# A change to a kernel

A Trainium2 kernel in raw Bass. Each change is traced through the code before it is run; then its result is given, and at the end why.

## The inputs

From the reference program:

~~~python
D_MODEL = 2048
BATCH = 1
SEQ = 256
DEPTH = 2
DEC_BATCH = 8
DEC_SEQ = 1
PAST_LEN = 2048
PAGE_SIZE = 128
N_EVEN = (DEPTH + 1) // 2
N_ODD = DEPTH // 2
HEAD_DIM = 128
H_A = D_MODEL // (2 * HEAD_DIM)
DK_A = HEAD_DIM
DV_A = HEAD_DIM
H_B = D_MODEL // (2 * HEAD_DIM)
DH_B = HEAD_DIM
MOBA_BLOCK = 256
MOBA_TOPK = 3
MOBA_QCHUNK = 16
ROT_DIM = DH_B // 4
ROPE_THETA = 500000.0
H_C = 8
DK_C = D_MODEL // H_C
DV_C = D_MODEL // H_C
RET_THETA = 10000.0
SCAN_CHUNK = 64
D_FF = 256 * ((8 * D_MODEL // 3 + 255) // 256)
CONV_W = 3
EPS = 1e-6
A_W = H_A * DK_A
B_W = H_B * DH_B
EVEN_IN = 4 * A_W + 3 * B_W
ODD_IN = 2 * H_C * DK_C + 2 * H_C * DV_C
PAGES_PER_BLOCK = MOBA_BLOCK // PAGE_SIZE
kernel_name = 'hgrn2_moba_retention_convffn_step'
_drawn_inputs = setup_inputs
def setup_inputs(seed: int = 0) -> dict:
    key = jax.random.key(seed)
    ks = jax.random.split(key, 24)
    f32 = jnp.float32
    n_pages = PAST_LEN // PAGE_SIZE
    used = DEC_BATCH * n_pages
    n_pool = used + max(1, used // 4)
    def nrm(k, shape, s):
        return jax.random.normal(k, shape, f32) * s
    perm = jax.random.permutation(ks[0], n_pool)
    page_table = perm[:used].reshape(DEC_BATCH, n_pages).astype(jnp.int32)
    return {
        'x_prompt': nrm(ks[1], (BATCH, SEQ, D_MODEL), 1.0),
        'x_sample': nrm(ks[2], (DEC_BATCH, DEC_SEQ, D_MODEL), 1.0),
        'cache_k': nrm(ks[3], (N_EVEN, n_pool, PAGE_SIZE, H_B, DH_B), 1.0),
        'cache_v': nrm(ks[4], (N_EVEN, n_pool, PAGE_SIZE, H_B, DH_B), 1.0),
        'page_table': page_table,
        'state_hgrn': nrm(ks[5], (N_EVEN, DEC_BATCH, H_A, DK_A, DV_A), 0.5),
        'state_ret': nrm(ks[6], (N_ODD, DEC_BATCH, H_C, DK_C, DV_C), 1.0),
        'state_conv': nrm(ks[7], (DEPTH, DEC_BATCH, CONV_W - 1, D_FF), 1.0),
        'norm_mix': 1.0 + nrm(ks[8], (DEPTH, D_MODEL), 0.05),
        'norm_ffn': 1.0 + nrm(ks[9], (DEPTH, D_MODEL), 0.05),
        'norm_final': 1.0 + nrm(ks[10], (D_MODEL,), 0.05),
        'w_in_even': nrm(ks[11], (N_EVEN, D_MODEL, EVEN_IN), D_MODEL ** -0.5),
        'w_out_even': nrm(ks[12], (N_EVEN, A_W + B_W, D_MODEL), (A_W + B_W) ** -0.5),
        'gn_hgrn': 1.0 + nrm(ks[13], (N_EVEN, A_W), 0.05),
        'lb_hgrn': nrm(ks[14], (N_EVEN, A_W), 0.5),
        'w_in_odd': nrm(ks[15], (N_ODD, D_MODEL, ODD_IN), D_MODEL ** -0.5),
        'w_out_odd': nrm(ks[16], (N_ODD, H_C * DV_C, D_MODEL), (H_C * DV_C) ** -0.5),
        'gn_ret': 1.0 + nrm(ks[17], (N_ODD, H_C * DV_C), 0.05),
        'w_ffn_in': nrm(ks[18], (DEPTH, D_MODEL, 2 * D_FF), D_MODEL ** -0.5),
        'conv_w': nrm(ks[19], (DEPTH, CONV_W, D_FF), CONV_W ** -0.5),
        'conv_b': nrm(ks[20], (DEPTH, D_FF), 0.01),
        'w_ffn_out': nrm(ks[21], (DEPTH, D_FF, D_MODEL), D_FF ** -0.5),
    }
def setup_inputs(seed=0):
    import zlib
    import numpy as np
    out = dict(_drawn_inputs(seed))
    spreads = {}
    factors = {'conv_b': 7.269}
    for name, (base, spread) in spreads.items():
        noise = np.random.default_rng([zlib.crc32(name.encode()), seed]).standard_normal(out[name].shape)
        drawn = base * np.exp(spread * noise) if base else spread * noise
        out[name] = jnp.asarray(drawn.astype(out[name].dtype))
    for name, factor in factors.items():
        out[name] = (out[name] * factor).astype(out[name].dtype)
    return out
~~~

## The kernel

This version passes the check below. Parts that the changes do not touch are left out, as marked.

~~~python
from contextlib import ExitStack
import numpy as np
import concourse.bass as bass
from concourse import mybir
F32 = mybir.dt.float32
F32R = mybir.dt.float32r
I32 = mybir.dt.int32
ALU = mybir.AluOpType
ACT = mybir.ActivationFunctionType
AX_X = mybir.AxisListType.X
P = 128
SEQ, DEC = 256, 8
TOK = SEQ + DEC
# ... lines 14 to 16 left out
HEADS = 8
PAGES = 16
PAGE = 128
BLOCKS = 8
TOPK = 3
# ... lines 22 to 28 left out
BIG = 1e30
CHUNKS = (16, 16, 12)
PAD = 2
VSLOTS = 7
WHOLE = (1, 5)
CONV_COLS = PAD + SEQ + 3 * DEC
CONV_OUT = CONV_COLS - 2
V_MIX0, V_FFN0, V_MIX1, V_FFN1, V_FINAL = (MT * n for n in range(5))
V_GNH = 5 * MT
# ... lines 38 to 44 stand in the diff
ZO = ZH * HEADS
ZQKV = Z_G
SLOT = ((1, Z_Q), (1, Z_Q + 1), (1, Z_K), (1, Z_K + 1), (0, Z_G), (0, Z_G + 1), (1, Z_V), (1, Z_V + 1))
class Steps:
    def __init__(self, sem, names):
        self.sem, self.names, self.K = sem, list(names), len(names)
        self.index = {n: k + 1 for k, n in enumerate(self.names)}
        assert len(self.index) == self.K
        self.next = 0
    def start(self, engine):
        engine.sem_inc(self.sem, 1)
    def one(self, name):
        assert self.names[self.next % self.K] == name, (self.names[self.next % self.K], name)
        self.next += 1
        return 1
    def at(self, name, turn=0):
        return turn * self.K + (1 + self.index[name])
    def before(self, turn):
        return turn * self.K + 1
class Phase:
    def __init__(self, kind, weights, first, tiles, ktu, src, t0):
        self.kind, self.w, self.first, self.n, self.ktu, self.src, self.t0 = kind, weights, first, tiles, ktu, src, t0
# ... lines 67 to 69 left out
def hybrid_step(nc, x_in, vecs, conv_state, w_even_in, w_even_out, w_odd_in, w_odd_out, w_f0_in, w_f0_o0, w_f0_o1,
# ... lines 71 to 74 left out
    with ctx:
        def sb(name, shape, dt=F32, stack=ctx):
            return stack.enter_context(nc.sbuf_tensor(name, shape, dt))
        def sem(name):
            return ctx.enter_context(nc.semaphore(name))
# ... lines 80 to 91 left out
        with ExitStack() as part:
# ... lines 93 to 96 left out
            vtok = sb("vtok", [P, 2, P], F32, part)
            blk = sb("blk", [P, 2 * P], F32, part)
            mx2 = sb("mx2", [P, 2], F32, part)
            nmx = sb("nmx", [P, 2], F32, part)
# ... lines 101 to 109 stand in the diff
        vec = sb("vec", [P, V_ALL])
        with ExitStack() as part:
            v_spare0 = sb("v_spare0", [P, HEADS * P], F32, part)
# ... lines 113 to 119 left out
        ones = sb("ones", [P, P])
        ident = sb("ident", [P, P])
        with ExitStack() as part:
# ... lines 123 to 129 stand in the diff
            ropeb = se("ropeb", [32, 2, TOK])
            rt = se("rt", [32, 2, TOK])
            perm = se("perm", [32, 32])
            eye8 = se("eye8", [8, 8])
            eye = se("eye", [P, 8, 8])
            pt = se("pt", [1, DEC * PAGES], I32)
            own = se("own", [P, DEC, HEADS])
            po = se("po", [P, DEC, HEADS])
            qk = se("qk", [P, HEADS, DEC])
            mxt = se("mxt", [P, DEC, HEADS])
            mxa = se("mxa", [P, DEC, HEADS])
            mx64 = se("mx64", [64, 1])
# ... lines 142 to 148 stand in the diff
                kring = sb("kring", [P, 4, HEADS * P], F32, sub)
# ... lines 150 to 219 left out
        st = [ctx.enter_context(nc.psum_tensor(f"stream{n}", [P, 512], F32)) for n in range(2)]
# ... lines 221 to 225 left out
        E_IN = add("z_even", w_even_in, 0, ZE, 4, hA)
# ... lines 227 to 249 left out
        hi_done, lo_done, unit_used, tile_free = sem("hi_done"), sem("lo_done"), sem("unit_used"), sem("tile_free")
# ... lines 251 to 262 left out
        RV = Steps(sem("rope_vector"), ["cos", "sin", "add"])
        q8_turned, q8_saved, q_picked, q_spread, q_copied = sem("q8_turned"), sem("q8_saved"), sem("q_picked"), sem("q_spread"), sem("q_copied")
        pt_landed = sem("pt_landed")
        k_landed = [sem(f"k_landed{n}") for n in range(4)]
        k_used, s_saved = sem("k_used"), sem("s_saved")
        kv_stored = sem("kv_stored")
        BV = Steps(sem("attn_vector"), ["masked", "max0", "max1", "negmax", "recip", "p0", "p1", "o_lo"])
        BA = Steps(sem("attn_scalar"), ["exp0", "exp1", "v_rows", "pT", "o_hi"])
        BP = Steps(sem("attn_tensor"), ["scores", "v_turned", "p_turned", "o"])
        GV = Steps(sem("hgrn_gates_vector"),
                   ["ls", "mxf", "cum", "c", "dk"] + [f"d{l}{s}" for l in range(LEVELS) for s in "lr"] + ["qe"])
        GA = Steps(sem("hgrn_gates_scalar"), ["abs", "exp", "ln", "ka", "fg", "dke", "levels"])
        gates_squashed = sem("gates_squashed")
        HV = Steps(sem("hgrn_vector"),
                   ["qdec", "vm", "qm"] + [f"{w}{c}" for c in range(2) for w in ("pra", "prb", "fold_a", "fold_b", "att")] + [ "s1", "s2", "s3", "s4"] + [f"sn{b}" for b in range(DEC)] + ["var", "n1", "n2", "rstd", "og", "gated", "o_lo"])
        HA = Steps(sem("hgrn_scalar"),
                   ["v_rows", "k_rows", "kv8", "ebl", "eb", "so8", "o_p", "o_s", "square", "lnv", "rough", "o_hi"])
# ... lines 280 to 294 stand in the diff
                   + ["att", "k0", "k1", "qm", "vm", "s0_0", "s0_1", "s0_2", "s0_3", "s1_0", "s1_1", "s1_2", "s1_3",
                      "mean", "oc", "var", "n1", "n2", "rstd", "og", "gated", "o_lo"])
        QA = Steps(sem("ret_scalar"), ["v_rows", "kv0", "kv1", "kv2", "kv3", "o_p", "sfin", "ro0", "ro1", "ro2", "ro3", "o_s", "square", "silu", "lnv", "rough", "o_hi"])
        QP = Steps(sem("ret_tensor"), ["v_turned", "att", "k_turned", "t8", "o", "sfin", "kv0_0", "kv0_1", "kv0_2", "kv0_3",
# ... lines 299 to 301 left out
        XV, NFA = Steps(sem("final_sum"), ["sum"]), sem("final_square")
        consts = [(ident[:, :], c_ident), (eye8[:, :], c_eye8), (eye[:, :, :], c_eye), (cau[:, :], c_causal),
# ... lines 304 to 310 stand in the diff
            return vec[:, bass.ds(t, 1)]
        def v_slot(n):
            n = n % VSLOTS
            return vring[:, n, :] if n < VSLOTS - 2 else (v_spare0, v_spare1)[n - VSLOTS + 2][:, :]
# ... lines 315 to 317 left out
        def _(sp):
            sp.dma_start(vec[:, :], vecs).then_inc(vec_landed, 16)
            for c in range(4):
                sp.dma_start(x[:, 4 * c:4 * c + 4, :], x_in[:, 4 * c:4 * c + 4, :]).then_inc(x_landed[c], 16)
            def hgrn_states():
                sp.wait_ge(lo_done, 4 * ZE)
# ... lines 324 to 343 left out
            def load_pair(p, i, at=None):
                for half in range(4):
                    n = p.ktu * P
                    row = (i * 2 + p.first if at is None else at) + half // 2
                    if not (isinstance(i, int) and p is phases[0] and i == 0):
                        row = row if isinstance(i, int) else sp.snap(row)
                        sp.wait_ge(lo_done, i * 8 + (p.u0 + 2 * half + 2 - SLOTS))
                        if p is E_OUT and isinstance(i, int):
                            raw_released(half)
                    src = p.w[bass.ds(row, 1), half % 2, :, :].rearrange("o p (s n) -> p (o s) n", s=2)
                    sp.dma_start(raw[:, 2 * half:2 * half + 2, 0:n], src).then_inc(raw_landed[half], 16)
            for p in phases:
# ... lines 356 to 360 left out
                if p is O_IN:
                    for i in range(ZQKV // 2):
                        load_pair(p, i)
                    with sp.Fori(0, HEADS - 1) as h:
# ... lines 365 to 370 stand in the diff
            for c in range(4):
                sp.wait_ge(y_ready, 4 * c + 4)
                sp.dma_start(y_out[:, 4 * c:4 * c + 4, :], x[:, 4 * c:4 * c + 4, :]).then_inc(y_stored, 16)
            sp.wait_ge(y_stored, 64)
        @block.tensor
        def _(pe):
            mm, tr = nc.tensor.matmul, nc.tensor.transpose
            for steps in (BP, HP, SP_, QP):
                steps.start(pe)
            def stream_tile(p, i, j, last_k=None, whole=False, between={}):
                bank = st[j][:, 0:TOK]
                if not (isinstance(i, int) and p.t0 + 2 * i + j < 2):
                    pe.wait_ge(tile_free, 2 * i + (p.t0 + j - 1))
                for k in range(4):
                    pe.wait_ge(lo_done, 8 * i + (p.u0 + 4 * j + k + 1))
                    for q in range(p.ktu):
                        kt, c = k * p.ktu + q, slice(q * P, (q + 1) * P)
                        hi, lo = whi[:, 4 * j + k, c], wlo[:, 4 * j + k, c]
                        first, last = kt == 0, kt == 4 * p.ktu - 1
                        if p is E_IN and isinstance(i, int) and i == 0 and j == 0:
                            pe.wait_ge(first_lo, kt + 1)
                        if last_k is not None and last:
                            pe.wait_ge(NV.sem, NV.at("lo", MT * last_k - 1))
                        if whole:
                            ins = mm(bank, wgain[:, 4 * j + k, c], x[:, kt, :], start=first, stop=last)
                            continue
                        mm(bank, hi, p.src[0][:, kt, :], start=first, stop=False)
                        mm(bank, hi, p.src[1][:, kt, :], start=False, stop=False)
                        ins = mm(bank, lo, p.src[0][:, kt, :], start=False, stop=last)
                    ins.then_inc(unit_used, 1)
                    if k in between:
                        between[k]()
# ... lines 403 to 420 left out
            def swap_halves(t):
                pe.wait_ge(tile_free, t + 1)
                if t >= 4:
                    pe.wait_ge(RV.sem, RV.at("sin", t - 4))
                mm(m[t % 4][0:32, 0:TOK], perm[:, :], ze[0:32, t, :], start=True, stop=True).then_inc(RP, 1)
# ... lines 426 to 448 left out
            def value_pages(b, first, last):
                if first == 0:
                    pe.wait_ge(pb_ready, b + 1)
                    if b:
                        pe.wait_ge(om_ready, 4 * b)
                for g in range(first, last):
                    n = PAGES * b + g
                    pe.wait_ge(v_landed[n % VSLOTS], 16 * (n // VSLOTS + 1))
                    for j in range(4):
                        ins = mm(st[0][32 * j:32 * j + 8, 0:2 * P], Pb[:, g * HEADS:(g + 1) * HEADS], v_slot(n)[:, j * 2 * P:(j + 1) * 2 * P],
                                 start=(g == 0), stop=(g == PAGES - 1), tile_position=(0, 32 * j))
                    ins.then_inc(v_used, 1)
            def value_columns(b):
# ... lines 462 to 464 left out
                for h in range(HEADS):
                    ins = mm(m[5][:, SEQ + h:SEQ + h + 1], om[:, h * P:(h + 1) * P], ones[32:40, 0:1], start=(h == 0), stop=(h == HEADS - 1),
                             skip_group_check=True)
# ... lines 468 to 474 stand in the diff
                ins.then_inc(HP.sem, HP.one("v_turned"))
                for c in range(2):
                    ins = tr(m[2][:, (2 + c) * P:(3 + c) * P], kd[par][:, c * P:(c + 1) * P], ident[:, :])
# ... lines 478 to 481 left out
                tr(m[5][0:8, P:2 * P], ze[:, Z_IA + h, SEQ:TOK], ident[:, :]).then_inc(HP.sem, HP.one("t8"))
                pe.wait_ge(GV.sem, GV.before(h + 1))
                for c, banks in enumerate(((0, 1), (3, 4))):
                    for l in range(LEVELS + 1):
                        s = slice(c * P, (c + 1) * P)
                        k_, q_ = (EL[:, l, s], QE[:, l, s]) if l < LEVELS else (ka[par][:, s], ze[:, Z_QA + h, s])
# ... lines 488 to 495 stand in the diff
                    r = slice((c % 2) * CHUNK, (c % 2 + 1) * CHUNK)
                    ins = mm(m[4 - c % 2][:, (c // 2) * P:(c // 2 + 1) * P], hk[r, c // 2, :], hv[r, c // 2, :], start=(c < 2),
                             stop=(c >= NCH - 2), skip_group_check=True)
# ... lines 499 to 511 left out
                value_pages(h, 10, 12)
                pe.wait_ge(HV.sem, HV.at(f"sn{DEC - 1}", h))
                for b in range(DEC):
                    ins = mm(m[3][0:8, 0:P], qm[:, b, :], S0[:, b, :], start=(b == 0), stop=(b == DEC - 1))
                ins.then_inc(HP.sem, HP.one("so"))
                attention_weights(h)
                pe.wait_ge(HA.sem, HA.at("so8", h))
                mm(m[4][:, 0:8], so8[:, :], ident[0:8, 0:8], start=True, stop=True).then_inc(HP.sem, HP.one("so_turned"))
                value_pages(h, 12, 16)
                pe.wait_ge(HA.sem, HA.at("square", h))
                mm(m[0][:, 0:TOK], ones[:, :], t1[:, :], start=True, stop=True).then_inc(HP.sem, HP.one("ssum"))
                attention_out(h)
                value_columns(h)
            def retention_stage(h, par, stage):
                z = ZH * par
                if stage == 0:
                    pe.wait_ge(QV.sem, QV.before(h))
                    pe.wait_ge(tile_free, ZH * h + (O_IN.t0 + ZQKV))
# ... lines 530 to 574 left out
                elif stage == 5:
                    pe.wait_ge(QA.sem, QA.at("ro3", h))
                    for e in range(2):
                        ins = mm(m[0][:, e * 8:(e + 1) * 8], ro4[:, e * P:(e + 1) * P], eye4[:, :], start=(e == 0), stop=(e == 1),
                                 skip_group_check=True)
# ... lines 580 to 609 left out
            def turn_queries():
                pe.wait_ge(RV.sem, RV.before(HEADS))
# ... lines 612 to 621 left out
            stream_tile(E_IN, 1, 0, between={1: lambda: swap_halves(0)})
            for t in range(3, HEADS):
# ... lines 624 to 656 stand in the diff
            pe.wait_ge(BA.sem, BA.before(HEADS))
            pe.wait_ge(HV.sem, HV.before(HEADS))
            pe.wait_ge(HA.sem, HA.before(HEADS))
            pe.wait_ge(TV.sem, TV.before(1))
# ... lines 661 to 703 left out
        def _(act):
# ... lines 705 to 786 left out
            def hgrn_gates(h, piece):
                par = h % 2
                if piece == 0:
                    act.wait_ge(GV.sem, GV.before(h))
                    A(g1[:, :], ze[:, Z_FA + h, :], ACT.Abs).then_inc(GA.sem, GA.one("abs"))
                    act.wait_ge(GA.sem, GA.at("abs", h))
                    A(g2[:, :], g1[:, :], ACT.Exp, scale=-1.0).then_inc(GA.sem, GA.one("exp"))
                    act.wait_ge(GA.sem, GA.at("exp", h))
                    A(g1[:, :], g2[:, :], ACT.Ln, bias=1.0).then_inc(GA.sem, GA.one("ln"))
                elif piece == 1:
                    act.wait_ge(GV.sem, GV.at("mxf", h))
                    A(ka[par][:, :], g2[:, :], ACT.Exp, scale=-1.0).then_inc(GA.sem, GA.one("ka"))
                    A(fg[par][:, :], lsg[:, SEQ:TOK], ACT.Exp).then_inc(GA.sem, GA.one("fg"))
                else:
                    act.wait_ge(GV.sem, GV.at("dk", h))
                    A(kd[par][:, :], kd[par][:, :], ACT.Exp).then_inc(GA.sem, GA.one("dke"))
                    act.wait_ge(GV.sem, GV.at(f"d{LEVELS - 1}r", h))
                    A(EL[:, :, :], EL[:, :, :], ACT.Exp).then_inc(GA.sem, GA.one("levels"))
# ... lines 805 to 811 stand in the diff
                A(hv[:, :, :], m[2][:, 0:SEQ].rearrange("p (s e) -> p s e", s=2), ACT.Copy).then_inc(HA.sem, HA.one("v_rows"))
                A(hk[:, :, :], m[2][:, SEQ:2 * SEQ].rearrange("p (s e) -> p s e", s=2), ACT.Copy).then_inc(HA.sem, HA.one("k_rows"))
                act.wait_ge(HP.sem, HP.at("t8", h))
                A(kv8[:, :], m[5][0:8, 0:2 * P], ACT.Copy).then_inc(HA.sem, HA.one("kv8"))
# ... lines 816 to 914 left out
            def copy_query(b):
# ... lines 916 to 920 left out
                ins.then_inc(q_copied, 1)
# ... lines 922 to 931 left out
            for b in range(DEC - 1):
# ... lines 933 to 938 stand in the diff
                            hi_tile(E_IN, b * 3 + (5 + c), j)
                copy_query(b + 1)
# ... lines 941 to 968 stand in the diff
            for j in range(2):
# ... lines 970 to 1015 left out
        def _(dve):
# ... lines 1017 to 1036 left out
                    .then_inc(NV.sem, NV.one("lo"))
                dve.wait_ge(NA.sem, t * 2 + NA.at("square", MT * (n - 1)))
                dve.wait_ge(NV.sem, t * 2 + NV.at("lo", MT * (n - 1)))
                v.tensor_tensor(acc[:, :], acc[:, :], sq[:, :], ALU.add).then_inc(NV.sem, NV.one("sum"))
# ... lines 1041 to 1068 left out
                        v.tensor_tensor(acc[:, :], acc[:, :], sq[:, :], ALU.add).then_inc(XV.sem, XV.one("sum"))
# ... lines 1070 to 1121 left out
            def rope(t):
                z_ = ze[0:32, t, :]
                dve.wait_ge(RP, t + 1)
                dve.wait_ge(RV.sem, RV.before(t))
                v.tensor_tensor(rt[:, 0, :], z_, ropeb[:, 0, :], ALU.mult).then_inc(RV.sem, RV.one("cos"))
                v.tensor_tensor(rt[:, 1, :], m[t % 4][0:32, 0:TOK], ropeb[:, 1, :], ALU.mult).then_inc(RV.sem, RV.one("sin"))
                dve.wait_ge(RV.sem, RV.at("sin", t))
                v.tensor_tensor(z_, rt[:, 0, :], rt[:, 1, :], ALU.add).then_inc(RV.sem, RV.one("add"))
            def score_page(b, g):
                dve.wait_ge(k_landed[g % 4], 64 * b + 16 * (g // 4 + 1))
                for h in range(HEADS):
                    kk = kring[:, g % 4, h * P:(h + 1) * P]
                    ins = v.tensor_tensor_reduce(kk, kk, qbc[:, b % 2, h * P:(h + 1) * P], 1.0, 0.0, ALU.mult, ALU.add,
                                                 Sb[:, g, h:h + 1])
# ... lines 1136 to 1143 stand in the diff
                v.tensor_tensor(sm[:, :], st[1][:, 0:384], cau[:, :], ALU.add).then_inc(BV.sem, BV.one("masked"))
                dve.wait_ge(BV.sem, BV.at("masked", h))
                for k, (a, b) in enumerate(((0, P), (P, 384))):
                    v.tensor_reduce(mx2[:, k:k + 1], sm[:, a:b], AX_X, ALU.max).then_inc(BV.sem, BV.one(f"max{k}"))
# ... lines 1148 to 1159 left out
            def hgrn_gates(h, piece):
# ... lines 1161 to 1190 left out
            def hgrn_head(h):
# ... lines 1192 to 1198 left out
                for c, (b0, b1) in enumerate(((m[0], m[1]), (m[3], m[4]))):
# ... lines 1200 to 1209 left out
                    v.tensor_tensor(pr[:, 0:2, :], pr[:, 0:2, :], pr[:, 2:4, :], ALU.add).then_inc(HV.sem, HV.one(f"fold_b{c}"))
# ... lines 1211 to 1216 stand in the diff
                dve.wait_ge(HP.sem, HP.at("U", h))
# ... lines 1218 to 1229 left out
                        .then_inc(HV.sem, HV.one(f"sn{b}"))
                attention_scale(h)
# ... lines 1232 to 1237 stand in the diff
                    v.tensor_tensor(om[:, j * 2 * P:(j + 1) * 2 * P], st[0][32 * j:32 * j + 8, 0:2 * P], blk[32 * j:32 * j + 8, :], ALU.mult)\
# ... lines 1239 to 1249 left out
                v.tensor_tensor(t2[:, :], t1[:, :], ze[:, Z_GA + h, :], ALU.mult).then_inc(HV.sem, HV.one("gated"))
                attention_out(h)
# ... lines 1252 to 1315 stand in the diff
                    for w, first, dst, s in (("q", z + Z_Q, qr, 1.0), ("k", z + Z_K, kr, RK ** -0.5)):
                        x1, x2 = zo[:, first, :], zo[:, first + 1, :]
                        if w == "q":
# ... lines 1319 to 1321 left out
                            dve.wait_ge(tile_free, ZH * h + (O_IN.t0 + ZQKV))
# ... lines 1323 to 1367 left out
                elif stage == 7:
# ... lines 1369 to 1375 left out
                    dve.wait_ge(QA.sem, QA.at("o_hi", h))
# ... lines 1377 to 1382 stand in the diff
                                       in1=hA[0][:, t, :].bitcast(F32), op0=ALU.mult, op1=ALU.subtract).then_inc(first_lo, 1)
                if t == 3:
                    lo_tile(E_IN, 0, 0)
# ... lines 1386 to 1396 left out
            share = (3, 3, 3, 3, 2, 2)
            for b in range(DEC - 1):
                g = 0
                dve.wait_ge(q_copied, b + 1)
                for n, k in enumerate(share):
                    if n in WHOLE:
                        pass_tile(E_IN, b * 3 + (5 + n // 2), n % 2)
# ... lines 1404 to 1409 stand in the diff
                save_scores(b)
            dve.wait_ge(q_copied, DEC)
            for n in range(4):
                lo_tile(E_IN, 26 + n // 2, n % 2)
                evac(E_IN, 25 + n // 2, n % 2)
                for g in range(4 * n, 4 * n + 4):
# ... lines 1416 to 1434 stand in the diff
            dve.wait_ge(HP.sem, HP.before(HEADS))
# ... lines 1436 to 1446 stand in the diff
            dve.wait_ge(kv_stored, 32)
# ... lines 1448 to 1468 left out
            def project(h, par, s):
                last = isinstance(h, int) and h == HEADS - 1
# ... lines 1471 to 1516 left out
        def _(pool):
            pool.dma_start(pt[:, :], page_table).then_inc(pt_landed, 16)
            pool.wait_ge(pt_landed, 16)
            def load_page(cache, ring, b, g, landed, used, first):
                page = pool.snap(pool.value_load(pt[0:1, bass.ds(b * PAGES + g, 1)], min_val=0, max_val=cache.shape[0] - 1))
                if not first:
                    pool.wait_ge(used, b * PAGES + (g - 3))
                pool.dma_start(ring[:, g % 4, :], cache[bass.ds(page, 1), :, :].rearrange("o t n -> t (o n)"))\
                    .then_inc(landed[g % 4], 16)
            for g in range(PAGES):
                load_page(cache_k, kring, 0, g, k_landed, k_used, g < 4)
# ... lines 1528 to 1546 stand in the diff
                    .then_inc(v_landed[n % VSLOTS], 16)
            pool.wait_ge(TV.sem, TV.before(1))
            pool.wait_ge(kv_stored, 32)
# ... lines 1550 to 1554 left out
            pool.wait_ge(unit_used, 4 * F0[-1].end())
# ... lines 1556 to 1572 left out
def _constants():
# ... lines 1574 to 1599 left out
    blk = np.zeros((P, 2, P), f)
    for h in range(HEADS):
        blk[32 * (h // 2) + h, h % 2] = 1
    blk = blk.reshape(P, 2 * P)
# ... lines 1604 to 1627 left out
    A, B = 4 * HEADS * P, HEADS * P
# ... lines 1629 to 1667 left out
~~~

## The check

Each version is built for the chip and then run in the instruction-level simulator with its race detector on. The run must end, and the outputs must be finite and agree with the reference within bounds. A version can fail by a data race, a semaphore race, a deadlock, NaN or inf, wrong values, a read of memory that it has not written, or a refusal by the build. The simulator fills memory that was never written with NaN and refuses most reads of bytes that still belong to an earlier tile.

## Change 1, to the kernel above

~~~diff
--- before.py
+++ after.py
@@ -38,7 +38,8 @@
 V_GNR = V_GNH + HEADS
 V_CONV = V_GNR + 2 * HEADS
 V_ALL = V_CONV + 2 * 4 * FT
-Z_QB, Z_KB, Z_VB, Z_QA, Z_FA, Z_IA, Z_GA = (HEADS * n for n in range(7))
+Z_QB, Z_KB, Z_GA, Z_IA, Z_FA, Z_QA, Z_VB = (HEADS * n for n in range(7))
+GROUPS = (0, 1, 6, 5, 4, 3, 2)
 ZE = 7 * HEADS
 Z_Q, Z_K, Z_V, Z_G = range(0, 8, 2)
 ZH = 8
@@ -101,9 +102,12 @@
             lsum = sb("lsum", [P, 2], F32, part)
             rl = sb("rl", [P, 2], F32, part)
         with ExitStack() as part:
-            G = sb("G", [P, DEC, BLOCKS, HEADS], F32, part)
-            cmp = sb("cmp", [P, DEC, BLOCKS, HEADS], F32, part)
-            rank = sb("rank", [P, DEC, BLOCKS, HEADS], F32, part)
+            G = sb("G", [64, BLOCKS], F32, part)
+            over = sb("over", [64, BLOCKS, BLOCKS], F32, part)
+            tie = sb("tie", [64, BLOCKS, BLOCKS], F32, part)
+            rank = sb("rank", [64, BLOCKS], F32, part)
+            drop = sb("drop", [64, BLOCKS], F32, part)
+            dropd = sb("dropd", [64, BLOCKS, 64], F32, part)
         sb("ring_space", [P, 2 * SLOTS, UNIT])
         x = sb("x", [P, MT, TOK])
         hA = (sb("hA_hi", [P, MT, TOK], F32R), sb("hA_lo", [P, MT, TOK], F32R))
@@ -123,7 +127,7 @@
             def se(name, shape, dt=F32):
                 return sb(name, shape, dt, part)
             ze = se("ze", [P, ZE, TOK])
-            S = se("S", [P, DEC, PAGES, HEADS])
+            S = se("S", [P, PAGES, DEC, HEADS])
             cau = se("cau", [P, 384])
             with ExitStack() as sub:
                 v_spare1 = sb("v_spare1", [P, HEADS * P], F32, sub)
@@ -142,7 +146,7 @@
             dg = se("dg", [64, 64])
             oS = se("oS", [P, HEADS, DEC])
             oS2 = se("oS2", [P, HEADS, DEC])
-            vs = se("vs", [P, HEADS, DEC])
+            before_ = se("before_", [64, BLOCKS, BLOCKS])
             Pb = se("Pb", [P, PAGES * HEADS])
             Sb = se("Sb", [P, PAGES, HEADS])
             with ExitStack() as sub:
@@ -280,15 +284,15 @@
         HP = Steps(sem("hgrn_tensor"),
                    ["v_turned", "k_turned", "t8", "lev0", "lev1", "U", "kv_a", "kv_b", "o", "so", "so_turned", "ssum"])
         h_s0_landed, hp_stored, hs_stored = sem("h_s0_landed"), sem("hp_stored"), sem("hs_stored")
-        SVn = (["qk", "vs", "clear_cmp", "rank0"] + [f"{w}{i}" for i in range(BLOCKS) for w in (("gt", "ge", "add") if 0 < i < BLOCKS - 1 else (("ge", "add") if i == 0 else ("gt", "add")))]
-               + ["keep", "minus", "bias", "tmax", "rmax", "diag", "mxa", "shift", "oshift", "tsum", "den", "rden", "p", "po"])
-        SV = Steps(sem("sel_vector"), SVn)
-        SA = Steps(sem("sel_scalar"), ["own", "G", "exp", "oexp"])
-        SP_ = Steps(sem("sel_tensor"), ["own", "gates", "mxT", "mxb", "den"])
+        SV = Steps(sem("sel_vector"), ["qk", "G", "over", "tie", "first", "worse", "rank", "drop", "dropd", "bias", "tmax", "rmax", "diag", "mxa", "shift",
+                                       "oshift", "tsum", "den", "rden"])
+        earlier_set = sem("earlier_set")
+        SA = Steps(sem("sel_scalar"), ["own", "exp", "oexp"])
+        SP_ = Steps(sem("sel_tensor"), ["own", "gates", "drop", "mxT", "mxb", "den"])
         v_landed = [sem(f"v_landed{n}") for n in range(VSLOTS)]
         v_used, v_saved = sem("v_used"), sem("v_saved")
         pb_ready, om_ready, o8_ready = sem("pb_ready"), sem("om_ready"), sem("o8_ready")
-        TV = Steps(sem("tail_vector"), ["pv", "sum", "lo"])
+        TV = Steps(sem("tail_vector"), ["pv", "sum", "share", "lo"])
         TA = Steps(sem("tail_scalar"), ["hi"])
         QV = Steps(sem("ret_vector"),
                    [f"{w}{s}" for w in "qk" for s in ("a", "b", "x1", "c", "d", "x2")]
@@ -304,7 +308,7 @@
                   (ropeb[:, :, :], c_rope_b), (perm[:, :], c_perm)]
         N_CONST = len(consts)
         oc_landed = sem("odd_const_landed")
-        hc_landed = sem("hgrn_const_landed")
+        hc_landed, blk_landed = sem("hgrn_const_landed"), sem("mask_landed")
         def tile(buf, t, a=0, b=TOK):
             return buf[:, bass.ds(t, 1), a:b].rearrange("p o n -> p (o n)")
         def col(t):
@@ -365,6 +369,11 @@
                         for n, (ahead, z) in enumerate(SLOT[::2]):
                             load_pair(p, h * (ZH // 2) + (ZQKV // 2 + n), h * ZH + (ZH * ahead + z))
                     load_pair(p, ZO // 2 - 1, ZO - 2)
+                    continue
+                if p is E_IN:
+                    for n, g in enumerate(GROUPS):
+                        with sp.Fori(n * HEADS // 2 + (n == 0), (n + 1) * HEADS // 2) as i:
+                            load_pair(p, i, i * 2 + HEADS * (g - n))
                     continue
                 with sp.Fori(1 if peeled else 0, p.n // 2) as i:
                     load_pair(p, i)
@@ -468,7 +477,8 @@
                 ins.then_inc(o8_ready, 1)
             def hgrn_head(h):
                 par = h % 2
-                value_pages(h, 0, 2)
+                if h:
+                    value_pages(h, 0, 2)
                 pe.wait_ge(GA.sem, GA.before(h + 1))
                 for c in range(2):
                     ins = tr(m[2][:, c * P:(c + 1) * P], ze[:, Z_IA + h, c * P:(c + 1) * P], ident[:, :])
@@ -488,8 +498,11 @@
                         ins = mm(m[banks[l // 4]][:, (l % 4) * P:(l % 4 + 1) * P], k_, q_, start=(l % 4 == 0),
                                  stop=(l in (3, LEVELS)), skip_group_check=True)
                     ins.then_inc(HP.sem, HP.one(f"lev{c}"))
+                if h == 0:
+                    pe.wait_ge(SV.sem, SV.at("tsum"))
+                    mm(st[0][:, 2 * P:2 * P + 64], ones[:, :], mxt[:, :, :], start=True, stop=True).then_inc(SP_.sem, SP_.one("den"))
                 attention_scores(h)
-                value_pages(h, 2, 6)
+                value_pages(h, 2 if h else 0, 6)
                 pe.wait_ge(HA.sem, HA.at("k_rows", h))
                 pe.wait_ge(HV.sem, HV.at("att1", h))
                 for c in range(NCH):
@@ -624,33 +637,35 @@
                 stream_tile(E_IN, t // 2, t % 2, between={0: lambda t=t: swap_halves(t - 2)})
             stream_tile(E_IN, 4, 0, between={0: lambda: (swap_halves(HEADS - 2), swap_halves(HEADS - 1)), 2: turn_queries})
             stream_tile(E_IN, 4, 1, between={0: first_query})
-            with pe.Fori(0, 7) as b:
+            def sample_tiles(b, keys):
                 for c in range(3):
                     for j in range(2):
-                        stream_tile(E_IN, b * 3 + (5 + c), j, whole=2 * c + j in WHOLE)
+                        t = (b * 3 + (5 + c)) * 2 + j
+                        swap = {0: lambda t=t: swap_halves(t - 2)} if keys and Z_KB <= t - 2 < Z_KB + HEADS else {}
+                        stream_tile(E_IN, b * 3 + (5 + c), j, whole=2 * c + j in WHOLE, between=swap)
                     if c == 1:
                         pe.wait_ge(q_picked, b + 2)
                         pe.wait_ge(q_copied, b + 1)
                         spread_query()
+            for b in range(2):
+                sample_tiles(b, True)
+            with pe.Fori(2, 7) as b:
+                sample_tiles(b, False)
             stream(E_IN, 26, 28)
-            pe.wait_ge(q_copied, DEC)
-            for h in range(HEADS):
-                swap_halves(Z_KB + h)
-            pe.wait_ge(RV.sem, RV.before(2 * HEADS))
-            pe.wait_ge(s_saved, DEC)
             pe.wait_ge(SV.sem, SV.at("qk"))
             mm(m[0][:, 0:64], ones[:, :], qk[:, :, :], start=True, stop=True).then_inc(SP_.sem, SP_.one("own"))
-            Sv = S[:, :, :, :].rearrange("p b (j two) h -> p b j two h", two=2)
-            for k in range(2):
-                ins = mm(m[1][:, :], ones[:, :], Sv[:, :, :, k, :], start=(k == 0), stop=(k == 1))
+            pe.wait_ge(s_saved, DEC)
+            for g in range(PAGES):
+                ins = mm(m[1][0:64, g // 2:g // 2 + 1], S[:, g, :, :].rearrange("p b h -> p (b h)"), ones[:, 0:1], start=(g == 0), stop=(g == PAGES - 1), skip_group_check=True)
             ins.then_inc(SP_.sem, SP_.one("gates"))
+            pe.wait_ge(q_copied, DEC)
+            pe.wait_ge(SV.sem, SV.at("dropd"))
+            mm(m[2][:, :], ones[0:64, :], dropd[:, :, :], start=True, stop=True).then_inc(SP_.sem, SP_.one("drop"))
             pe.wait_ge(SV.sem, SV.at("tmax"))
-            tr(m[2][0:64, 0:P], mxt[:, :, :].rearrange("p b h -> p (b h)"), ident[:, :]).then_inc(SP_.sem, SP_.one("mxT"))
+            tr(m[3][0:64, 0:P], mxt[:, :, :].rearrange("p b h -> p (b h)"), ident[:, :]).then_inc(SP_.sem, SP_.one("mxT"))
             pe.wait_ge(SV.sem, SV.at("diag"))
-            mm(m[3][:, 0:64], ones[0:64, :], dg[:, :], start=True, stop=True).then_inc(SP_.sem, SP_.one("mxb"))
-            pe.wait_ge(SV.sem, SV.at("tsum"))
-            mm(m[4][:, 0:64], ones[:, :], mxt[:, :, :], start=True, stop=True).then_inc(SP_.sem, SP_.one("den"))
-            pe.wait_ge(SV.sem, SV.before(1))
+            mm(m[4][:, 0:64], ones[0:64, :], dg[:, :], start=True, stop=True).then_inc(SP_.sem, SP_.one("mxb"))
+            pe.wait_ge(SV.sem, SV.at("oshift"))
             for h in range(HEADS):
                 hgrn_head(h)
             pe.wait_ge(BV.sem, BV.before(HEADS))
@@ -805,7 +820,7 @@
             def take_weights(b):
                 if b:
                     act.wait_ge(v_used, PAGES * b)
-                A(Pb[:, :], S[:, b, :, :].rearrange("p g h -> p (g h)"), ACT.Copy).then_inc(pb_ready, 1)
+                A(Pb[:, :].rearrange("p (g h) -> p g h", h=HEADS), S[:, :, b, :], ACT.Copy).then_inc(pb_ready, 1)
             def hgrn_head(h):
                 par, more = h % 2, h + 1 < HEADS
                 act.wait_ge(HP.sem, HP.at("k_turned", h))
@@ -933,6 +948,11 @@
                 pick_query(b + 1)
                 for c in range(3):
                     for j in range(2):
+                        if (b, c, j) == (5, 1, 0):
+                            act.wait_ge(tile_free, Z_IA + HEADS)
+                            A(ze[:, Z_IA:Z_IA + HEADS, :], ze[:, Z_IA:Z_IA + HEADS, :], ACT.Silu).then_inc(gates_squashed, 1)
+                        if (b, c, j) == (5, 2, 0):
+                            A(ze[:, Z_GA:Z_GA + HEADS, :], ze[:, Z_GA:Z_GA + HEADS, :], ACT.Sigmoid).then_inc(gates_squashed, 1)
                         if 2 * c + j in WHOLE:
                             gain_tile(E_IN, b * 3 + (5 + c), j)
                         else:
@@ -941,28 +961,22 @@
             for i in (26, 27):
                 for j in range(2):
                     hi_tile(E_IN, i, j)
-            act.wait_ge(tile_free, ZE)
-            A(ze[:, Z_IA:Z_IA + HEADS, :], ze[:, Z_IA:Z_IA + HEADS, :], ACT.Silu).then_inc(gates_squashed, 1)
-            A(ze[:, Z_GA:Z_GA + HEADS, :], ze[:, Z_GA:Z_GA + HEADS, :], ACT.Sigmoid).then_inc(gates_squashed, 1)
             nc.scalar.preload_act_table_set("natural_log_exp_and_others")
-            act.wait_ge(unit_used, 4 * ZE)
             act.wait_ge(k_used, PAGES * DEC)
             act.wait_ge(gates_squashed, 2)
+            hgrn_gates(0, 0)
             act.wait_ge(SP_.sem, SP_.at("own"))
             A(own[:, :, :], m[0][:, 0:64].rearrange("p (h b) -> p b h", h=HEADS), ACT.Copy).then_inc(SA.sem, SA.one("own"))
-            act.wait_ge(SP_.sem, SP_.at("gates"))
-            A(G[:, :, :, :].rearrange("p b j h -> p (b j h)"), m[1][:, :], ACT.Copy).then_inc(SA.sem, SA.one("G"))
-            hgrn_gates(0, 0)
             hgrn_gates(0, 1)
+            hgrn_gates(0, 2)
             act.wait_ge(SV.sem, SV.at("oshift"))
             A(S[:, :, :, :], S[:, :, :, :], ACT.Exp, scale=P ** -0.5).then_inc(SA.sem, SA.one("exp"))
             A(po[:, :, :], po[:, :, :], ACT.Exp, scale=P ** -0.5).then_inc(SA.sem, SA.one("oexp"))
-            hgrn_gates(0, 2)
-            act.wait_ge(SV.sem, SV.before(1))
+            act.wait_ge(SA.sem, SA.at("oexp"))
             take_weights(0)
             for h in range(HEADS):
                 hgrn_head(h)
-            act.wait_ge(TV.sem, TV.at("sum"))
+            act.wait_ge(TV.sem, TV.at("share"))
             A(hA[0][:, HEADS:MT, SEQ:TOK], oS2[:, :, :], ACT.Copy).then_inc(TA.sem, TA.one("hi"))
             act.wait_ge(kv_stored, 32)
             act.wait_ge(om_ready, 4 * DEC)
@@ -1136,8 +1150,7 @@
                 ins.then_inc(k_used, 1)
             def save_scores(b):
                 dve.wait_ge(k_used, PAGES * (b + 1))
-                v.tensor_copy(S[:, bass.ds(b, 1), :, :].rearrange("p o g h -> p (o g h)"),
-                              Sb[:, :, :].rearrange("p g h -> p (g h)")).then_inc(s_saved, 1)
+                v.tensor_copy(S[:, :, b, :], Sb[:, :, :]).then_inc(s_saved, 1)
                 dve.wait_ge(s_saved, b + 1)
             def attention_softmax(h):
                 dve.wait_ge(BP.sem, BP.at("scores", h))
@@ -1211,6 +1224,8 @@
                     dve.wait_ge(HV.sem, HV.at(f"fold_b{c}", h))
                     v.tensor_tensor(Aatt[:, c, :], pr[:, 0, :], pr[:, 1, :], ALU.add).then_inc(HV.sem, HV.one(f"att{c}"))
                 attention_softmax(h)
+                if h == 0:
+                    sample_shares()
                 if more:
                     hgrn_gates(h + 1, 0)
                     hgrn_gates(h + 1, 1)
@@ -1232,6 +1247,7 @@
                 if more:
                     hgrn_gates(h + 1, 2)
                 dve.wait_ge(v_used, PAGES * (h + 1))
+                dve.wait_ge(blk_landed, 16)
                 if h:
                     dve.wait_ge(o8_ready, h)
                 for j in range(4):
@@ -1252,64 +1268,54 @@
                 dve.wait_ge(HA.sem, HA.at("o_hi", h))
                 v.tensor_tensor(hA[1][:, h, :], t2[:, :], hA[0][:, h, :].bitcast(F32), ALU.subtract).then_inc(HV.sem, HV.one("o_lo"))
             def select_blocks():
-                v.memset(cmp[:, :, :, :], 0.0).then_inc(SV.sem, SV.one("clear_cmp"))
-                v.memset(rank[:, :, :, :], 0.0).then_inc(SV.sem, SV.one("rank0"))
-                dve.wait_ge(SA.sem, SA.at("G"))
-                last = "rank0"
-                for i in range(BLOCKS):
-                    dve.wait_ge(SV.sem, SV.at(last))
-                    if i > 0:
-                        v.tensor_tensor(cmp[:, :, 0:i, :], G[:, :, i:i + 1, :].to_broadcast([P, DEC, i, HEADS]), G[:, :, 0:i, :],
-                                        ALU.is_gt).then_inc(SV.sem, SV.one(f"gt{i}"))
-                        last = f"gt{i}"
-                    if i < BLOCKS - 1:
-                        n = BLOCKS - 1 - i
-                        v.tensor_tensor(cmp[:, :, i + 1:BLOCKS, :], G[:, :, i:i + 1, :].to_broadcast([P, DEC, n, HEADS]),
-                                        G[:, :, i + 1:BLOCKS, :], ALU.is_ge).then_inc(SV.sem, SV.one(f"ge{i}"))
-                        last = f"ge{i}"
-                    dve.wait_ge(SV.sem, SV.at(last))
-                    if i > 0:
-                        ins = v.tensor_tensor(rank[:, :, 0:i, :], rank[:, :, 0:i, :], cmp[:, :, 0:i, :], ALU.add)
-                    if i < BLOCKS - 1:
-                        ins = v.tensor_tensor(rank[:, :, i + 1:BLOCKS, :], rank[:, :, i + 1:BLOCKS, :], cmp[:, :, i + 1:BLOCKS, :], ALU.add)
-                    ins.then_inc(SV.sem, SV.one(f"add{i}"))
-                    last = f"add{i}"
-                dve.wait_ge(SV.sem, SV.at(last))
-                v.tensor_scalar(cmp[:, :, :, :], rank[:, :, :, :], float(TOPK), -1.0, ALU.is_lt, ALU.add).then_inc(SV.sem, SV.one("keep"))
-                dve.wait_ge(SV.sem, SV.at("keep"))
-                v.tensor_scalar(cmp[:, :, :, :], cmp[:, :, :, :], BIG, None, ALU.mult).then_inc(SV.sem, SV.one("minus"))
-                dve.wait_ge(SV.sem, SV.at("minus"))
-                Sv = S[:, :, :, :].rearrange("p b (j two) h -> p (b j) two h", two=2)
-                kb = cmp[:, :, :, :].rearrange("p b j h -> p (b j) h")[:, :, None, :].to_broadcast([P, DEC * BLOCKS, 2, HEADS])
                 dve.wait_ge(SP_.sem, SP_.at("gates"))
-                hgrn_gates(0, 0)
+                v.tensor_copy(G[:, :], m[1][0:64, 0:BLOCKS]).then_inc(SV.sem, SV.one("G"))
+                dve.wait_ge(SV.sem, SV.at("G"))
+                other, this = G[:, None, :].to_broadcast([64, BLOCKS, BLOCKS]), G[:, :, None].to_broadcast([64, BLOCKS, BLOCKS])
+                v.tensor_tensor(over[:, :, :], other, this, ALU.is_gt).then_inc(SV.sem, SV.one("over"))
+                v.tensor_tensor(tie[:, :, :], other, this, ALU.is_equal).then_inc(SV.sem, SV.one("tie"))
+                dve.wait_ge(earlier_set, BLOCKS)
+                dve.wait_ge(SV.sem, SV.at("tie"))
+                v.tensor_tensor(tie[:, :, :], tie[:, :, :], before_[:, :, :], ALU.mult).then_inc(SV.sem, SV.one("first"))
+                dve.wait_ge(SV.sem, SV.at("first"))
+                v.tensor_tensor(over[:, :, :], over[:, :, :], tie[:, :, :], ALU.add).then_inc(SV.sem, SV.one("worse"))
+                dve.wait_ge(SV.sem, SV.at("worse"))
+                v.tensor_reduce(rank[:, :], over[:, :, :], AX_X, ALU.add).then_inc(SV.sem, SV.one("rank"))
+                dve.wait_ge(SV.sem, SV.at("rank"))
+                v.tensor_scalar(drop[:, :], rank[:, :], float(TOPK), -BIG, ALU.is_ge, ALU.mult).then_inc(SV.sem, SV.one("drop"))
+                dve.wait_ge(SV.sem, SV.at("drop"))
+                v.tensor_tensor(dropd[:, :, :], ident[0:64, None, 0:64].to_broadcast([64, BLOCKS, 64]),
+                                drop[:, :, None].to_broadcast([64, BLOCKS, 64]), ALU.mult).then_inc(SV.sem, SV.one("dropd"))
+                dve.wait_ge(hc_landed, 32)
+                hgrn_gates(0, 1)
+                dve.wait_ge(SP_.sem, SP_.at("drop"))
+                Sv = S[:, :, :, :].rearrange("p (j two) b h -> p j two (b h)", two=2)
+                kb = m[2][:, :].rearrange("p (j r) -> p j r", j=BLOCKS)[:, :, None, :].to_broadcast([P, BLOCKS, 2, 64])
                 v.tensor_tensor(Sv, Sv, kb, ALU.add).then_inc(SV.sem, SV.one("bias"))
                 dve.wait_ge(SV.sem, SV.at("bias"))
-                v.tensor_reduce(mxt[:, :, :], S[:, :, :, :].rearrange("p b g h -> p b h g"), AX_X, ALU.max).then_inc(SV.sem, SV.one("tmax"))
-                hgrn_gates(0, 1)
+                v.tensor_reduce(mxt[:, :, :], S[:, :, :, :].rearrange("p g b h -> p b h g"), AX_X, ALU.max).then_inc(SV.sem, SV.one("tmax"))
+                hgrn_gates(0, 2)
                 dve.wait_ge(SP_.sem, SP_.at("mxT"))
-                v.tensor_reduce(mx64[:, :], m[2][0:64, 0:P], AX_X, ALU.max).then_inc(SV.sem, SV.one("rmax"))
+                v.tensor_reduce(mx64[:, :], m[3][0:64, 0:P], AX_X, ALU.max).then_inc(SV.sem, SV.one("rmax"))
                 dve.wait_ge(SV.sem, SV.at("rmax"))
                 v.tensor_scalar(dg[:, :], ident[0:64, 0:64], mx64[:, :], None, ALU.mult).then_inc(SV.sem, SV.one("diag"))
                 dve.wait_ge(SP_.sem, SP_.at("mxb"))
-                v.tensor_tensor(mxa[:, :, :], m[3][:, 0:64].rearrange("p (b h) -> p b h", b=DEC), own[:, :, :], ALU.max)\
+                dve.wait_ge(SA.sem, SA.at("own"))
+                v.tensor_tensor(mxa[:, :, :], m[4][:, 0:64].rearrange("p (b h) -> p b h", b=DEC), own[:, :, :], ALU.max)\
                     .then_inc(SV.sem, SV.one("mxa"))
                 dve.wait_ge(SV.sem, SV.at("mxa"))
-                v.tensor_tensor(S[:, :, :, :], S[:, :, :, :], mxa[:, :, None, :].to_broadcast([P, DEC, PAGES, HEADS]), ALU.subtract)\
+                v.tensor_tensor(S[:, :, :, :], S[:, :, :, :], mxa[:, None, :, :].to_broadcast([P, PAGES, DEC, HEADS]), ALU.subtract)\
                     .then_inc(SV.sem, SV.one("shift"))
                 v.tensor_tensor(po[:, :, :], own[:, :, :], mxa[:, :, :], ALU.subtract).then_inc(SV.sem, SV.one("oshift"))
-                hgrn_gates(0, 2)
+                hgrn_gates(0, 3)
                 dve.wait_ge(SA.sem, SA.at("oexp"))
-                v.tensor_reduce(mxt[:, :, :], S[:, :, :, :].rearrange("p b g h -> p b h g"), AX_X, ALU.add).then_inc(SV.sem, SV.one("tsum"))
+                v.tensor_reduce(mxt[:, :, :], S[:, :, :, :].rearrange("p g b h -> p b h g"), AX_X, ALU.add).then_inc(SV.sem, SV.one("tsum"))
+            def sample_shares():
                 dve.wait_ge(SP_.sem, SP_.at("den"))
-                v.tensor_tensor(mxa[:, :, :], m[4][:, 0:64].rearrange("p (b h) -> p b h", b=DEC), po[:, :, :], ALU.add)\
+                v.tensor_tensor(mxa[:, :, :], st[0][:, 2 * P:2 * P + 64].rearrange("p (b h) -> p b h", b=DEC), po[:, :, :], ALU.add)\
                     .then_inc(SV.sem, SV.one("den"))
                 dve.wait_ge(SV.sem, SV.at("den"))
                 v.reciprocal(own[:, :, :], mxa[:, :, :]).then_inc(SV.sem, SV.one("rden"))
-                dve.wait_ge(SV.sem, SV.at("rden"))
-                v.tensor_tensor(S[:, :, :, :], S[:, :, :, :], own[:, :, None, :].to_broadcast([P, DEC, PAGES, HEADS]), ALU.mult)\
-                    .then_inc(SV.sem, SV.one("p"))
-                v.tensor_tensor(po[:, :, :], po[:, :, :], own[:, :, :], ALU.mult).then_inc(SV.sem, SV.one("po"))
             def retention_stage(h, par, stage):
                 z = ZH * par
                 if stage == 0:
@@ -1377,6 +1383,10 @@
                     v.tensor_tensor(mixed[1][:, bass.ds(h * 2, 2), :], qr[:, :, :], mixed[0][:, bass.ds(h * 2, 2), :].bitcast(F32),
                                     ALU.subtract).then_inc(QV.sem, QV.one("o_lo"))
             v.memset(ones[:, :], 1.0).then_inc(consts_set, 1)
+            v.memset(before_[:, :, :], 0.0).then_inc(earlier_set, 1)
+            dve.wait_ge(earlier_set, 1)
+            for n in range(1, BLOCKS):
+                v.memset(before_[:, n, 0:n], 1.0).then_inc(earlier_set, 1)
             for t in range(MT):
                 dve.wait_ge(first_hi, t + 1)
                 v.scalar_tensor_tensor(out=hA[1][:, t, :], in0=x[:, t, :], scalar=vec[:, V_MIX0 + t:V_MIX0 + t + 1],
@@ -1404,6 +1414,9 @@
                     else:
                         lo_tile(E_IN, b * 3 + (5 + n // 2), n % 2)
                     evac(E_IN, b * 3 + (4 + n // 2), n % 2)
+                    t = 6 * b + HEADS + n
+                    if Z_KB <= t - 2 < Z_KB + HEADS:
+                        rope(t - 2)
                     for _ in range(k):
                         score_page(b, g)
                         g += 1
@@ -1416,19 +1429,14 @@
                     score_page(DEC - 1, g)
             turn_over(E_IN, None)
             save_scores(DEC - 1)
-            for h in range(HEADS):
-                rope(Z_KB + h)
             dve.wait_ge(RV.sem, RV.before(2 * HEADS))
+            dve.wait_ge(tile_free, ZE)
             v.tensor_tensor(qk[:, :, :], ze[:, Z_QB:Z_QB + HEADS, SEQ:TOK], ze[:, Z_KB:Z_KB + HEADS, SEQ:TOK], ALU.mult)\
                 .then_inc(SV.sem, SV.one("qk"))
-            v.tensor_copy(vs[:, :, :], ze[:, Z_VB:Z_VB + HEADS, SEQ:TOK]).then_inc(SV.sem, SV.one("vs"))
-            dve.wait_ge(SV.sem, SV.at("vs"))
             dve.wait_ge(unit_used, 4 * ZE)
-            dve.wait_ge(hc_landed, 48)
-            dve.wait_ge(gates_squashed, 2)
+            dve.wait_ge(lo_done, 4 * ZE)
+            hgrn_gates(0, 0)
             select_blocks()
-            dve.wait_ge(SV.sem, SV.before(1))
-            hgrn_gates(0, 3)
             for h in range(HEADS):
                 hgrn_head(h)
             dve.wait_ge(HV.sem, HV.before(HEADS))
@@ -1436,11 +1444,13 @@
             dve.wait_ge(hs_stored, 16 * HEADS)
             dve.wait_ge(hp_stored, 16 * HEADS)
             dve.wait_ge(SV.sem, SV.before(1))
-            v.tensor_tensor(oS2[:, :, :], po[:, :, :].rearrange("p b h -> p h b"), vs[:, :, :], ALU.mult)\
+            v.tensor_tensor(oS2[:, :, :], po[:, :, :].rearrange("p b h -> p h b"), ze[:, Z_VB:Z_VB + HEADS, SEQ:TOK], ALU.mult)\
                 .then_inc(TV.sem, TV.one("pv"))
             dve.wait_ge(v_saved, DEC)
             dve.wait_ge(TV.sem, TV.at("pv"))
             v.tensor_tensor(oS2[:, :, :], oS2[:, :, :], oS[:, :, :], ALU.add).then_inc(TV.sem, TV.one("sum"))
+            dve.wait_ge(TV.sem, TV.at("sum"))
+            v.tensor_tensor(oS2[:, :, :], oS2[:, :, :], own[:, :, :].rearrange("p b h -> p h b"), ALU.mult).then_inc(TV.sem, TV.one("share"))
             dve.wait_ge(TA.sem, TA.at("hi"))
             v.tensor_tensor(hA[1][:, HEADS:MT, SEQ:TOK], oS2[:, :, :], hA[0][:, HEADS:MT, SEQ:TOK].bitcast(F32), ALU.subtract)\
                 .then_inc(TV.sem, TV.one("lo"))
@@ -1528,19 +1538,20 @@
             with pool.Fori(1, DEC) as b:
                 for g in range(PAGES):
                     load_page(cache_k, kring, b, g, k_landed, k_used, False)
-            pool.wait_ge(tile_free, ZE)
-            pool.wait_ge(RV.sem, RV.before(2 * HEADS))
-            pool.dma_start(kT_out, ze[:, Z_KB:Z_KB + HEADS, :]).then_inc(kv_stored, 16)
-            pool.dma_start(vT_out, ze[:, Z_VB:Z_VB + HEADS, :]).then_inc(kv_stored, 16)
-            pool.wait_ge(unit_used, 4 * ZE)
-            pool.wait_ge(lo_done, 4 * ZE)
             pool.wait_ge(k_used, PAGES * DEC)
             pool.wait_ge(q_copied, DEC)
             pool.dma_start(reset[:, :], c_reset).then_inc(hc_landed, 16)
-            pool.dma_start(blk[:, :], c_blk).then_inc(hc_landed, 16)
             pool.dma_start(levm[:, :, :], c_level).then_inc(hc_landed, 16)
+            pool.wait_ge(tile_free, ZE)
+            pool.wait_ge(RV.sem, RV.before(2 * HEADS))
+            pool.wait_ge(unit_used, 4 * ZE)
+            pool.wait_ge(lo_done, 4 * ZE)
+            pool.dma_start(blk[:, :], c_blk).then_inc(blk_landed, 16)
             for n in range(PAGES * DEC):
                 page = pool.snap(pool.value_load(pt[0:1, n:n + 1], min_val=0, max_val=cache_v.shape[0] - 1))
+                if n == VSLOTS:
+                    pool.dma_start(kT_out, ze[:, Z_KB:Z_KB + HEADS, :]).then_inc(kv_stored, 16)
+                    pool.dma_start(vT_out, ze[:, Z_VB:Z_VB + HEADS, :]).then_inc(kv_stored, 16)
                 if n >= VSLOTS:
                     pool.wait_ge(v_used, n - VSLOTS + 1)
                 pool.dma_start(v_slot(n), cache_v[bass.ds(page, 1), :, :].rearrange("o t n -> t (o n)"))\
~~~

### Trace

1. Hunks in order.
 - Z_* slots are renumbered and `GROUPS` is added.
 - `G`, `over`, `tie`, `rank`, `drop`, `dropd` replace the 512-wide tiles.
 - `S` becomes [P, PAGES, DEC, HEADS], and `vs` gives way to `before_`.
 - SV, SA, SP_ and TV name lists change, with new `earlier_set` and `blk_landed`.
 - SP loads E_IN by group.
 - PE: head 0 delays its value pages and writes "den" into `st[0][:, 256:320]`. Key swaps move into the stream. Gates go to m[1], drop to m[2], mxT to m[3], mxb to m[4].
 - ACT: squashing moves earlier, and the G copy and some waits go.
 - DVE: new save, selection, `sample_shares`, key ropes in the stream, tail "share".
 - Pool: constants earlier, kT/vT stores at n == 7.

2. Do weights match slots? The old groups were QB, KB, VB, QA, FA, IA, GA = 0..6. The new order QB, KB, GA, IA, FA, QA, VB needs old groups 0, 1, 6, 5, 4, 3, 2, which is `GROUPS`. The loops are i = 1..3, 4..7, 8..11, up to 24..27. At n = 2, g = 6, i = 8 the row is 16 + 32 = 48, the old GA start. At n = 6, i = 27 the row is 54 - 32 = 22, and `half // 2` adds 1 to reach 23. This matches.

3. Do key swaps and ropes pair? PE at b = 0 has t = 10..15 and swaps 8..13. At b = 1, t = 16..21 and it swaps 14 and 15. DVE has t = 6b + 8 + n: b = 0, n = 2..5 ropes 8..11, and b = 1, n = 0..3 ropes 12..15. Swap 12 runs in tile 14 and needs the sine step of rope 8, issued at DVE n = 2. Lo tile 14 comes at n = 4, later still. Swap 8 needs tile_free 9, from the evacuation of tile 8 at n = 0. No cycle appears. The banks of `spread_query` are left out, so its relation to m[0..3] cannot be settled.

4. Is squashing too early? ACT waits `tile_free, Z_IA + HEADS` = 32 before Silu on slots 24..31, and GA in 16..23 is evacuated by then. At (5, 1, 0) ACT is about to prepare tile 42, so 32 evacuations do not depend on its later work. `gates_squashed` reaches 2 before the gates. FA occupies 32..39, and its abs step waits for k_used 128. DVE raises that after evacuating tile 53, and its queue is strict FIFO. The homes of g1 and g2 are left out.

5. Is selection equal to the old one? Gates: each page gives lhsT [128,64] and one ones column, output `m[1][0:64, g//2]`. Page 0 has start. By the PSUM page of the Trainium skill that clears the bank's bits, so page 2 overwrites column 1 and page 3 adds. Page 15 finishes column 7. `over[r,j,i]` is G[i] > G[j], and ties count when i < j through `before_[n,0:n]`. Eight memsets raise `earlier_set` to 8. Rank at least 3 gives -1e30. The diagonal spreads drop[r,j] to column 64j + r, matching the (b h) order of S. Dims of [P,8,2,64] with one PSUM input are legal. All 512 output columns fit one bank.

6. SV emission: qk, G, over, tie, first, worse, rank, drop, dropd, bias, tmax, rmax, diag, mxa, shift, oshift, tsum, then den, rden. The 19 names agree. PE waits dropd, tmax, diag, oshift, and later tsum. ACT waits oshift. DVE waits for SA own before mxa, so m[0] and m[2..4] have been read before oshift lets head 0 reuse them. Removing normalisation keeps values: oS2 = (po·v + oS) × 1/den in the tail.

7. Space: G 32 + over 256 + tie 256 + rank 32 + drop 32 + dropd 2048 = 2656 bytes, against 6144 before. `before_` takes 256 bytes, as `vs` did. These overlay ring space, and DVE waits unit_used and lo_done at 4·ZE first. blk's DMA waits both too. reset and levm now load before those waits; their placement is left out.

8. Is PE's v page start in head 0 ordered with "den"? PE emits `mm(st[0][:, 2 * P:2 * P + 64], ...)`, `attention_scores(0)`, then `value_pages(0, 0, 6)`, which writes `st[0][32 * j:32 * j + 8, 0:2 * P]`. That is the same 2 KiB bank, columns 0..255 beside 256..319. The byte ranges are disjoint, and start at g = 0 clears bits only, so the den values survive.

9. Who reads st[0] meanwhile? DVE's `sample_shares` reads `st[0][:, 2 * P:2 * P + 64]` on all partitions, hence all four quadrants. It waits only for SP_ "den". It stands after att1 and `attention_softmax(0)`, which waits for BP "scores", raised before value_pages begins. PE's waits for page 0 are pb_ready 1, v_landed 16 and, as b = 0, no om_ready. ACT raises pb_ready after oexp, with no link to SV "den". Pages 0..6 land in slots without any v_used wait. PE writes of pages 0..5 thus have no wait on the DVE read, and the DVE read has none on v_used.

10. Could a later wait close it? The next PE wait, HV att1, comes after all 24 page matmuls, and att1 itself precedes the share read. The om path is guarded by v_used 16 and om_ready, yet those guard different accesses. The old code put den in m[4] and waited `SV.before(1)` before any head; both are gone. The PSUM page states that two engines on one bank and quadrant collide even at disjoint columns, and that ordering must go by bank. The hazard is therefore open.

11. Remaining places: kT/vT stores read slots nobody writes before kv_stored 32. The "pv" read of ze comes before the DVE wait on kv_stored, and ACT waits for "share". blk_landed precedes the om products. Nothing else fails in the printed lines.

12. The weights, swaps, ranking and step counts hold. The one concrete fault is the unordered sharing of bank st[0] by the DVE read of den and PE's first value pages. The forecast is a bank conflict; the doubt is whether the detector counts disjoint columns.

Verdict before the run: it fails with a data race (chance of passing: 42 in 100).

### Result

The version failed with a data race.

~~~text
PsumBankConflict: PSUM bank conflict (core 0): DVE READ(stream0) and the earlier PE WRITE(stream0) both use PSUM bank 0, partitions 0-31, and nothing orders them: the earlier instruction is PE instruction #2372 and engine DVE is only synchronized with PE instructions through #2339.
Prior Instruction I-3006 :  PE Matmult wait:S[v_landed6]>=16 out=[dt.float32@stream0_set:[[512, 8], [1, 256]]] in=[dt.float32@v_spare1_set:[[1024, 128], [1, 256]], dt.float32@Pb_set+48:[[128, 128], [1, 8]]] start_tensor_calc=False stop_tensor_calc=False tile_size=(128, 32) tile_position=(0, 0) 
Current Instruction I-14134 : DVE TensorTensor wait:S[sel_tensor]>=7 out=[dt.float32@mxa_set:[[64, 128], [1, 64]]] in=[dt.float32@stream0_set+256:[[512, 128], [1, 64]], dt.float32@po_set:[[64, 128], [1, 64]]] op=AluOpType.add  update:S[sel_vector]++1
~~~

## Trying a fix

Steps 9 and 10 found this. `sel_tensor`>=7 is SP_ "den" and `stream0_set+256` the share read; `Pb_set+48` with `v_landed6` is page 6, one beyond step 9's pages. PE must wait for SV "den" before page 0; sharing ahead of the softmax keeps that wait dependent only on printed work.

~~~diff
--- before.py
+++ after.py
@@ -503,4 +503,6 @@
                     mm(st[0][:, 2 * P:2 * P + 64], ones[:, :], mxt[:, :, :], start=True, stop=True).then_inc(SP_.sem, SP_.one("den"))
                 attention_scores(h)
+                if h == 0:
+                    pe.wait_ge(SV.sem, SV.at("den"))
                 value_pages(h, 2 if h else 0, 6)
                 pe.wait_ge(HA.sem, HA.at("k_rows", h))
@@ -1224,7 +1226,7 @@
                     dve.wait_ge(HV.sem, HV.at(f"fold_b{c}", h))
                     v.tensor_tensor(Aatt[:, c, :], pr[:, 0, :], pr[:, 1, :], ALU.add).then_inc(HV.sem, HV.one(f"att{c}"))
-                attention_softmax(h)
                 if h == 0:
                     sample_shares()
+                attention_softmax(h)
                 if more:
                     hgrn_gates(h + 1, 0)
~~~

Every page write of `st[0]` now follows the DVE read of the sums. That read needs only SP_ "den", issued earlier on PE, and att1, which needs lev0 and lev1, also issued earlier, so no cycle appears. "rden" follows "den" through a DVE wait, so the new wait has no semaphore race. Bank contents and step counts stay. The remaining doubt is a later fault around the tail or the moved stores that this one hid. Chance of passing: 80 in 100.

The patched version passed the check.

The pass confirms the order: every page write to `st[0]` now follows the share read, and no deadlock shows in the simulator; the patched version was not run on a chip. The patch cures the fault and gives up head 0's overlap of page products with DVE's work from the attention levels through the share read. The phrase "dependent only on printed work" is too strong: parts of DVE's path to att1 are left out, so its needs were guessed. The PE wait on `SV.at("den")` is the line that orders the bank; moving `sample_shares()` adds no PE wait on the read, and neither line was tested alone.

## Why change 1 failed

The deciding rule is in the PSUM page of the Trainium skill: order engines by bank and quadrant, not by address. Before the change the denominators went to `m[4]`, and PE waited for `SV.before(1)` before any head, so their read was over before the first page product. On a chip an overlap in time raises `PSUM_COLLISION`, and colliding reads mostly return wrong data, so harm is possible there (not run).

The trace in hindsight. Steps 8 to 10 decided it: shared bank, disjoint columns, and no wait between the page matmuls and the share read. One detail in step 10 is false: the next PE wait after the first value pages is `HA.at("k_rows", h)`, and `att1` comes after it. Neither depends on the share read, so the conclusion of step 10 stands. Recounts agree: 19 vector names, 2656 against 6144 bytes, 24 matmuls for six pages, tiles 42 and 53. The result settles step 12's doubt: the detector counts disjoint columns of one bank. Step 3 left `spread_query`'s banks open, and steps 4 and 7 left buffer placement open. The patched version keeps those parts unchanged, so its run shows no fault in them in the simulator. Step 9 also relied on the left-out body of `attention_scores`.

To carry over. When a change parks a small matmul result in spare columns of a PSUM bank that another accumulation fills, check that every VectorE or ScalarE access to it is ordered against that accumulation's writes by bank and quadrant, including writes issued later.
